# A change to a kernel

A Trainium2 kernel in Tile. Each change is traced through the code before it is run; then its result is given, and at the end why.

## The inputs

From the reference program:

~~~python
D_MODEL = 2048
BATCH = 1
SEQ = 512
DEPTH = 1
RG_WIDTH = D_MODEL // 2
RG_BLOCKS = 16
RG_BLOCK_DIM = RG_WIDTH // RG_BLOCKS
RG_CONV = 4
RG_C = 8.0
ATTN_HEADS = 8
ATTN_HEAD_DIM = 64
ATTN_V_DIM = 2 * ATTN_HEAD_DIM
ATTN_QK_WIDTH = ATTN_HEADS * 2 * ATTN_HEAD_DIM
ATTN_WIDTH = ATTN_HEADS * ATTN_V_DIM
MIX_WIDTH = RG_WIDTH + ATTN_WIDTH
IN_WIDTH = 2 * RG_WIDTH + 2 * ATTN_QK_WIDTH + ATTN_WIDTH
IN_SPLITS = (RG_WIDTH, 2 * RG_WIDTH, 2 * RG_WIDTH + ATTN_QK_WIDTH, 2 * RG_WIDTH + 2 * ATTN_QK_WIDTH)
D_FF = 5632
FFN_CONV = 3
Q_BLOCK = 128
DEEPNORM_ALPHA = (2.0 * DEPTH) ** 0.25
DEEPNORM_BETA = (8.0 * DEPTH) ** -0.25
LN_EPS = 1e-5
RMS_EPS = 1e-5
kernel_name = "hymba_rglru_diffattn_alibi_convffn_deepnorm"
_drawn_inputs = setup_inputs
def setup_inputs(seed: int = 0) -> dict:
    key = jax.random.key(seed)
    ks = jax.random.split(key, 24)
    f32 = jnp.float32
    nrm = lambda k, shape, s: jax.random.normal(k, shape, f32) * s
    a0 = jax.random.uniform(ks[9], (DEPTH, RG_WIDTH), f32, minval=0.9, maxval=0.999)
    return {
        "x": jax.random.normal(ks[0], (BATCH, SEQ, D_MODEL), f32),
        "w_in": nrm(ks[1], (DEPTH, D_MODEL, IN_WIDTH), D_MODEL ** -0.5),
        "rg_conv_w": nrm(ks[2], (DEPTH, RG_CONV, RG_WIDTH), RG_CONV ** -0.5),
        "rg_conv_b": nrm(ks[3], (DEPTH, RG_WIDTH), 0.01),
        "rg_gate_a_w": nrm(ks[4], (DEPTH, RG_BLOCKS, RG_BLOCK_DIM, RG_BLOCK_DIM), RG_BLOCK_DIM ** -0.5),
        "rg_gate_a_b": nrm(ks[5], (DEPTH, RG_WIDTH), 0.01),
        "rg_gate_x_w": nrm(ks[6], (DEPTH, RG_BLOCKS, RG_BLOCK_DIM, RG_BLOCK_DIM), RG_BLOCK_DIM ** -0.5),
        "rg_gate_x_b": nrm(ks[7], (DEPTH, RG_WIDTH), 0.01),
        "rg_lambda": jnp.log(a0) - jnp.log1p(-a0),
        "lam_q1": nrm(ks[10], (DEPTH, ATTN_HEAD_DIM), 0.1),
        "lam_k1": nrm(ks[11], (DEPTH, ATTN_HEAD_DIM), 0.1),
        "lam_q2": nrm(ks[12], (DEPTH, ATTN_HEAD_DIM), 0.1),
        "lam_k2": nrm(ks[13], (DEPTH, ATTN_HEAD_DIM), 0.1),
        "subln_g": 1.0 + nrm(ks[14], (DEPTH, ATTN_V_DIM), 0.02),
        "w_out": nrm(ks[15], (DEPTH, MIX_WIDTH, D_MODEL), MIX_WIDTH ** -0.5 * DEEPNORM_BETA),
        "ln_mix_g": 1.0 + nrm(ks[16], (DEPTH, D_MODEL), 0.02),
        "ln_mix_b": nrm(ks[17], (DEPTH, D_MODEL), 0.02),
        "w_up": nrm(ks[18], (DEPTH, D_MODEL, 2 * D_FF), D_MODEL ** -0.5),
        "ffn_conv_w": nrm(ks[19], (DEPTH, FFN_CONV, 2 * D_FF), FFN_CONV ** -0.5),
        "ffn_conv_b": nrm(ks[20], (DEPTH, 2 * D_FF), 0.01),
        "w_down": nrm(ks[21], (DEPTH, D_FF, D_MODEL), D_FF ** -0.5 * DEEPNORM_BETA),
        "ln_ffn_g": 1.0 + nrm(ks[22], (DEPTH, D_MODEL), 0.02),
        "ln_ffn_b": nrm(ks[23], (DEPTH, D_MODEL), 0.02),
    }
def setup_inputs(seed=0):
    import zlib
    import numpy as np
    out = dict(_drawn_inputs(seed))
    spreads = {}
    factors = {'rg_conv_b': 23.838,
     'rg_gate_a_b': 200.0,
     'rg_gate_x_b': 187.259,
     'lam_q1': 8.0,
     'subln_g': 8.0,
     'ln_mix_g': 2.768,
     'ln_mix_b': 2.697,
     'ffn_conv_b': 8.0,
     'ln_ffn_g': 22.619,
     'ln_ffn_b': 23.016,
     'rg_gate_a_w': 3.454}
    for name, (base, spread) in spreads.items():
        noise = np.random.default_rng([zlib.crc32(name.encode()), seed]).standard_normal(out[name].shape)
        drawn = base * np.exp(spread * noise) if base else spread * noise
        out[name] = __import__('jax').numpy.asarray(drawn.astype(out[name].dtype))
    for name, factor in factors.items():
        out[name] = (out[name] * factor).astype(out[name].dtype)
    return out
~~~

## The kernel

This version passes the check below.

~~~python
import math
from contextlib import ExitStack
import concourse.bass as bass
import concourse.tile as tile
from concourse import mybir
from concourse._compat import with_exitstack
from concourse.bass_utils import run_bass_kernel_spmd as _run
from concourse.masks import make_identity
F32 = mybir.dt.float32
F32R = mybir.dt.float32r
AF = mybir.ActivationFunctionType
ALU = mybir.AluOpType
PSUM = bass.MemoryType.PSUM
P = 128
S = 512
D = 2048
KT = D // P
RG = 1024
RGT = RG // P
H = 8
DH = 64
QB = S // P
DFF = 5632
FT = DFF // P
CHUNKS = [20, 20, 4]
ALPHA = 2.0 ** 0.25
LN_EPS = 1e-5
RMS_EPS = 1e-5
LAM_INIT = 0.8 - 0.6 * math.exp(-0.3 * 0)
NEG = -3.4028234663852886e38
C_CONVW = 0
C_CONVB = C_CONVW + RGT * 4
C_BA = C_CONVB + RGT
C_BX = C_BA + RGT
C_LAM = C_BX + RGT
C_SUB = C_LAM + RGT
C_G1 = C_SUB + 1
C_B1 = C_G1 + KT
C_G2 = C_B1 + KT
C_B2 = C_G2 + KT
C_FW = C_B2 + KT
C_FB = C_FW + 2 * FT * 3
C_LQ = C_FB + 2 * FT
NC_ = C_LQ + 4 * DH
A_BUFS = 60
T_BUFS = 12
RAW_BUFS = 3
RAW_UP = 5
W_BUFS = 3
TK = 0.65
LAG = 5.0
WARM = 7
HALF = S // 2
AHEAD = 5
PLAN = [
    ("v", 0), ("qk", 0), ("x", 0), ("x", 1), ("rec", 0), ("qk", 1), ("g", 0), ("g", 1),
    ("qk", 2), ("x", 2), ("x", 3), ("rec", 1), ("qk", 3), ("g", 2), ("g", 3),
    ("v", 1), ("qk", 4), ("x", 4), ("x", 5), ("rec", 2), ("qk", 5), ("x", 6), ("x", 7),
    ("rec", 3), ("qk", 6), ("qk", 7), ("g", 4), ("g", 5), ("g", 6), ("g", 7),
]
PLAIN = 4
PRODUCTS = ["p1", "p5", "p6", "p2", "p7", "p3", "p4"]
POOL_DT = [2, 5, 8, 11, 14]
DVE_DT = [3, 7, 11, 15]
ORDER = [8, 9, 10, 11, 12, 13, 0, 1, 2, 3, 4, 5, 14, 15, 6, 7]
def f32(ap):
    return ap.bitcast(F32)
@with_exitstack
def trunk_kernel(ctx, tc, xT, w_qkg, w_v, gate_w, w_out0, w_out, w_up0, w_up, w_down, consts, out):
    nc = tc.nc
    const = ctx.enter_context(tc.tile_pool(name="const", bufs=1))
    wp = ctx.enter_context(tc.tile_pool(name="wp", bufs=1))
    act = ctx.enter_context(tc.tile_pool(name="act", bufs=1))
    tmp = ctx.enter_context(tc.tile_pool(name="tmp", bufs=1))
    early = ctx.enter_context(ExitStack())
    rawp = early.enter_context(tc.tile_pool(name="rawp", bufs=1))
    att = early.enter_context(tc.tile_pool(name="att", bufs=1))
    dram = ctx.enter_context(tc.tile_pool(name="dram", bufs=1, space=bass.MemoryType.DRAM))
    psum = ctx.enter_context(tc.tile_pool(name="psum", bufs=1, space=PSUM))
    def bank():
        return psum.tile([P, S], F32, tag="ps", bufs=8, name="ps")
    def a_tile(dt=F32R, name="a"):
        return act.tile([P, S], dt, tag="a", bufs=A_BUFS, name=name)
    def t_tile(dt=F32, name="t"):
        return tmp.tile([P, S], dt, tag="t", bufs=T_BUFS, name=name)
    def small(n, name="sm"):
        return tmp.tile([P, n], F32, tag="sm", bufs=16, name=name, padded_shape=[P, 8])
    def split(src, hi=None, lo=None, mk=a_tile):
        hi = mk(F32R, "hi") if hi is None else hi
        lo = mk(F32R, "lo") if lo is None else lo
        nc.scalar.activation(hi, src, AF.Copy)
        nc.vector.tensor_tensor(lo, src, f32(hi), ALU.subtract)
        return hi, lo
    def mm3(ps, w, x, first, last, onto=False):
        for n, (a, b) in enumerate(((w[0], x[0]), (w[0], x[1]), (w[1], x[0]))):
            nc.tensor.matmul(
                ps, a, b, start=first and n == 0, stop=last and n == 2, skip_group_check=onto
            )
    def mm2(ps, w, x, first, last, onto=False):
        n = ps.shape[-1] // 2
        steps = [(ps, w[0], x), (ps[:, :n], w[1], x[:, :n])]
        for k, (o, a, b) in enumerate(reversed(steps) if last else steps):
            nc.tensor.matmul(
                o, a, b, start=first and k == 0, stop=last and k == 1, skip_group_check=onto
            )
    clock = [0.0]
    side = []
    def spawn(gen, delay):
        side.append([clock[0] + delay, gen])
    def tick(us):
        clock[0] += us
        for task in list(side):
            while task[0] <= clock[0]:
                try:
                    task[0] = clock[0] + next(task[1])
                except StopIteration:
                    side.remove(task)
                    break
    class Weights:
        def __init__(self):
            self.srcs, self.raws, self.parts = [], [], []
            self.pool, self.bufs, self.hold = rawp, RAW_BUFS, False
        def push(self, srcs, keep=False):
            self.srcs.extend((src, keep) for src in srcs)
        def push_tile(self, w, keep=False):
            self.push([w[:, n * 1024 : (n + 1) * 1024] for n in range(2)], keep)
        def raw(self):
            return self.pool.tile([P, 1024], F32, tag="raw", bufs=self.bufs, name="raw")
        def pair(self):
            return [
                wp.tile([P, 1024], F32R, tag=f"w{z}", bufs=W_BUFS, name=f"w{z}") for z in ("hi", "lo")
            ]
        def load(self, upto=RAW_BUFS):
            while self.srcs and len(self.raws) < upto and not self.hold:
                raw = self.raw()
                src, keep = self.srcs.pop(0)
                n = src.shape[-1]
                nc.sync.dma_start(raw[:, :n], src)
                self.raws.append((raw, n, keep))
        def split(self):
            raw, n, keep = self.raws.pop(0)
            halves = []
            if not keep:
                pair = self.pair()
            for i in range(n // 512):
                c = slice(i * 512, (i + 1) * 512)
                to = [None, None] if keep else [z[:, c] for z in pair]
                halves.append(split(raw[:, c], *to))
            self.parts.append(halves)
        def take(self):
            self.load()
            while self.raws and len(self.parts) < 2:
                self.split()
                self.load()
            return self.parts.pop(0)
    W = Weights()
    cst = const.tile([P, NC_], F32, name="cst")
    def col(i, n=1):
        return cst[:, i : i + n]
    ident = const.tile([P, P], F32, name="ident")
    ones = const.tile([P, P], F32, name="ones")
    ones_r = const.tile([P, P], F32R, name="ones_r")
    eps_ln = const.tile([P, 1], F32, name="eps_ln")
    eps_rms = const.tile([P, 1], F32, name="eps_rms")
    ndist = const.tile([P, S + P], F32, name="ndist")
    nlam = const.tile([P, 1], F32, name="nlam")
    subg = const.tile([P, 1], F32, name="subg")
    c8 = const.tile([P, RGT], F32, name="c8")
    nc8 = const.tile([P, RGT], F32, name="nc8")
    def constants():
        make_identity(nc, ident)
        nc.vector.memset(ones, 1.0)
        nc.vector.tensor_copy(ones_r, ones)
        nc.vector.memset(eps_ln, LN_EPS)
        nc.vector.memset(eps_rms, RMS_EPS)
        ndi = t_tile(mybir.dt.int32, "ndi")
        nc.gpsimd.iota(ndi, pattern=[[1, S]], base=-(S - P), channel_multiplier=-1)
        nc.gpsimd.tensor_copy(ndist[:, :S], ndi)
        nc.gpsimd.memset(ndist[:, S:], NEG)
        nc.gpsimd.affine_select(
            out=ndist[:, S - P : S],
            in_=ndist[:, S - P : S],
            compare_op=ALU.is_ge,
            fill=NEG,
            base=0,
            pattern=[[-1, P]],
            channel_multiplier=1,
        )
        lam_p = small(2, "lam_p")
        lprod = t_tile(F32, "lprod")
        for i in range(2):
            o = C_LQ + 2 * i * DH
            nc.vector.tensor_tensor(
                lprod[:, i * DH : (i + 1) * DH], col(o, DH), col(o + DH, DH), ALU.mult
            )
            nc.vector.reduce_sum(
                lam_p[:, i : i + 1], lprod[:, i * DH : (i + 1) * DH], axis=mybir.AxisListType.X
            )
        lam_e = small(2, "lam_e")
        nc.scalar.activation(lam_e, lam_p, AF.Exp)
        nc.vector.tensor_tensor(nlam, lam_e[:, 1:2], lam_e[:, 0:1], ALU.subtract)
        nc.vector.tensor_scalar_add(nlam, nlam, -LAM_INIT)
        nc.vector.tensor_scalar_mul(subg, col(C_SUB), 1.0 - LAM_INIT)
        lam = col(C_LAM, RGT)
        labs = small(RGT, "labs")
        nc.scalar.activation(labs, lam, AF.Abs)
        u = small(RGT, "u")
        nc.scalar.activation(u, labs, AF.Exp, scale=-1.0)
        den = small(RGT, "den")
        nc.vector.tensor_scalar_add(den, u, 2.0)
        nc.vector.reciprocal(den, den)
        s_ = small(RGT, "s")
        nc.vector.tensor_tensor(s_, u, den, ALU.mult)
        s2 = small(RGT, "s2")
        nc.vector.tensor_tensor(s2, s_, s_, ALU.mult)
        poly = small(RGT, "poly")
        nc.vector.memset(poly, 1.0 / 19.0)
        for k in range(17, 0, -2):
            nc.vector.tensor_tensor(poly, poly, s2, ALU.mult)
            nc.vector.tensor_scalar_add(poly, poly, 1.0 / k)
        nc.vector.tensor_tensor(poly, poly, s_, ALU.mult)
        lmin = small(RGT, "lmin")
        nc.vector.tensor_scalar(lmin, lam, 0.0, 8.0, ALU.min, ALU.mult)
        nc.vector.scalar_tensor_tensor(c8, poly, -16.0, lmin, ALU.mult, ALU.add)
        nc.vector.tensor_scalar_mul(nc8, c8, -1.0)
    mix = [None] * KT
    x = [None] * KT
    warm = t_tile(F32R, "warm")
    nc.vector.memset(f32(warm), 0.0)
    wps = bank()
    for _ in range(WARM):
        nc.tensor.matmul(wps, warm[:, :P], warm, start=True, stop=True)
    vt = [None] * QB
    def load_x(kt):
        if kt < KT:
            x[kt] = t_tile(F32, "xraw")
            nc.sync.dma_start(x[kt], xT[kt])
    def v_proj(n):
        pv = [bank() for _ in range(QB)]
        if n == 0:
            load_x(0)
            W.load(1)
            load_x(1)
            W.load(2)
            load_x(2)
            load_x(3)
            W.load(3)
        for unit in range(KT // 2):
            if n == 0:
                x[2 * unit] = split(x[2 * unit])
            parts = W.take()
            if n + unit == 0:
                parts += W.take()
            if n == 0:
                x[2 * unit + 1] = split(x[2 * unit + 1])
                load_x(2 * unit + 4)
                load_x(2 * unit + 5)
            for i in range(2):
                kt = 2 * unit + i
                for tt in range(QB):
                    xs = [z[:, tt * P : (tt + 1) * P] for z in x[kt]]
                    mm3(pv[tt], xs, parts[i], kt == 0, kt == KT - 1)
                tick(4 * TK)
            if n == 0 and unit == 0:
                nc.sync.dma_start(cst, consts)
            if n == 0 and unit == 4:
                constants()
        for tt in range(QB):
            vt[tt] = split(pv[tt])
    def proj():
        ps = bank()
        for half in range(2):
            parts = W.take()
            for kk in range(8):
                kt = half * 8 + kk
                hi, lo = parts[kk // 4]
                c = slice((kk % 4) * P, (kk % 4 + 1) * P)
                mm3(ps, (hi[:, c], lo[:, c]), x[kt], kt == 0, kt == KT - 1)
                if kt < KT - 1:
                    tick(TK)
        return ps
    def attention(h, q, k, v):
        bias = att.tile([P, S + P], F32, tag="bias", bufs=1, name="bias")
        nc.gpsimd.tensor_scalar(
            bias, ndist, float(2.0 ** (-8.0 * (h + 1) / H)), 0.0, ALU.mult, ALU.add
        )
        def scores(qb):
            L = max((qb + 1) * P, 256)
            off = (QB - 1 - qb) * P
            mx = small(2, "mx")
            sc = []
            for c in range(2):
                ps = bank()
                qs = q[c][:, qb * P : (qb + 1) * P]
                nc.tensor.matmul(ps[:, :L], qs, k[c][:, :L], start=True, stop=False)
                nc.tensor.matmul(ps[:, :L], qs, k[2 + c][:, :L], start=False, stop=True)
                s = t_tile(F32, "s")
                nc.vector.tensor_tensor_reduce(
                    s[:, :L], ps[:, :L], bias[:, off : off + L], scale=1.0, scalar=NEG,
                    op0=ALU.add, op1=ALU.max, accum_out=mx[:, c : c + 1],
                )
                sc.append(s)
            nmx = small(2, "nmx")
            nc.vector.tensor_scalar_mul(nmx, mx, -1.0)
            den = small(2, "den")
            for c in range(2):
                nc.scalar.activation(
                    sc[c][:, :L], sc[c][:, :L], AF.Exp, bias=nmx[:, c : c + 1],
                    accum_out=den[:, c : c + 1],
                )
            rec = small(2, "rec")
            nc.vector.reciprocal(rec, den)
            nc.vector.tensor_tensor(rec[:, 1:2], rec[:, 1:2], nlam, ALU.mult)
            L = (qb + 1) * P
            nc.vector.tensor_scalar_mul(sc[0][:, :L], sc[0][:, :L], rec[:, 0:1])
            nc.vector.scalar_tensor_tensor(
                sc[0][:, :L], sc[1][:, :L], rec[:, 1:2], sc[0][:, :L], ALU.mult, ALU.add
            )
            return sc[0]
        def turn(qb, w, wt):
            pt = bank()
            for kb in range(qb + 1):
                nc.tensor.transpose(
                    pt[:, kb * P : (kb + 1) * P], w[:, kb * P : (kb + 1) * P], ident
                )
            src = pt[:, : (qb + 1) * P].rearrange("p (b q) -> p b q", q=P)
            dst = slice((qb % 2) * P, (qb % 2 + 1) * P)
            hi, lo = (z[:, : qb + 1, dst] for z in wt)
            nc.scalar.activation(hi, src, AF.Copy)
            nc.vector.tensor_tensor(lo, src, f32(hi), ALU.subtract)
        def pair(pr):
            n = 2 * (pr + 1)
            return [
                att.tile([P, n, 2 * P], F32R, tag=f"wt{pr}", bufs=2, name="wt") for _ in range(2)
            ]
        def values(po, pr, wt):
            n = 2 * (pr + 1)
            for kb in range(n):
                vs = [z[:, (h % 4) * P : (h % 4 + 1) * P] for z in v[kb]]
                mm3(
                    po[:, pr * 2 * P : (pr + 1) * 2 * P], vs, [z[:, kb, :] for z in wt],
                    kb == 0, kb == n - 1,
                )
        po = None
        prev = scores(0)
        yield LAG
        for pr in range(2):
            wt = pair(pr)
            for z in wt:
                nc.gpsimd.memset(f32(z[:, 2 * pr + 1, :P]), 0.0)
            cur = scores(2 * pr + 1)
            turn(2 * pr, prev, wt)
            yield LAG
            if pr == 0:
                prev = scores(2)
            turn(2 * pr + 1, cur, wt)
            yield LAG
            if pr == 0:
                po = bank()
            values(po, pr, wt)
        sq = t_tile(F32, "sq")
        nc.scalar.activation(sq, po, AF.Square)
        sqs = split(sq, mk=t_tile)
        yield 4.0
        pss = bank()
        for i in range(2):
            nc.tensor.matmul(pss, ones_r, sqs[i], start=i == 0, stop=i == 1)
        rs = t_tile(F32, "rs")
        nc.scalar.activation(rs, pss, AF.Sqrt, scale=1.0 / P, bias=eps_rms)
        nc.vector.reciprocal(rs, rs)
        o = a_tile(F32, "mix")
        nc.vector.scalar_tensor_tensor(o, po, subg, rs, ALU.mult, ALU.mult)
        mix[RGT + h] = o
    def rg_in(j):
        ps = proj()
        uu = t_tile(F32, "uu")
        nc.scalar.activation(
            uu, ps, AF.Identity, scale=col(C_CONVW + 4 * j + 3), bias=col(C_CONVB + j)
        )
        for t in range(1, 4):
            nc.vector.scalar_tensor_tensor(
                uu[:, t:], ps[:, : S - t], col(C_CONVW + 4 * j + 3 - t), uu[:, t:],
                ALU.mult, ALU.add,
            )
        return uu, split(uu, mk=t_tile)
    def recurrence(j0, us, w):
        hi, lo = w
        gates = []
        for i, (uu, s) in enumerate(us):
            for g in range(2):
                c = slice((2 * i + g) * P, (2 * i + g + 1) * P)
                pg = bank()
                mm3(pg, (hi[:, c], lo[:, c]), s, True, True)
                gt = t_tile(F32, "gt")
                nc.scalar.activation(gt, pg, AF.Sigmoid, bias=col((C_BA, C_BX)[g] + j0 + i))
                gates.append(gt)
        ms, as_ = [], []
        for i in range(2):
            j, r = j0 + i, gates[2 * i]
            a = t_tile(F32, "a")
            nc.scalar.activation(a, r, AF.Exp, scale=c8[:, j : j + 1])
            nc.scalar.activation(r, r, AF.Tanh, scale=nc8[:, j : j + 1])
            as_.append(a)
        for i in range(2):
            uu, ig, r, a = us[i][0], gates[2 * i + 1], gates[2 * i], as_[i]
            nc.gpsimd.tensor_tensor(ig, ig, uu, ALU.mult)
            m = t_tile(F32, "m")
            nc.vector.tensor_tensor(m, a, a, ALU.mult)
            nc.vector.scalar_tensor_tensor(m, m, 1.0, r, ALU.add, ALU.mult)
            ms.append(m)
        for m in ms:
            nc.scalar.activation(m, m, AF.Sqrt)
        for i in range(2):
            nc.vector.tensor_tensor(ms[i], ms[i], gates[2 * i + 1], ALU.mult)
            hh = a_tile(F32, "hh")
            nc.vector.tensor_tensor_scan(hh, as_[i], ms[i], 0.0, ALU.mult, ALU.add)
            mix[j0 + i] = hh
        yield 0.0
    def rg_gate(j):
        ps = proj()
        g = t_tile(F32, "gg")
        nc.scalar.activation(g, ps, AF.Gelu_apprx_tanh)
        nc.vector.tensor_tensor(mix[j], mix[j], g, ALU.mult)
    def qk_of(h):
        comp = [slice(0, DH), slice(DH, P)]
        ps = proj()
        q = [a_tile(F32R, "q") for _ in range(2)]
        for c in range(2):
            own, other = comp[c], comp[1 - c]
            nc.scalar.activation(q[c][own], ps[own], AF.Copy, scale=DH**-0.5)
            nc.vector.scalar_tensor_tensor(
                q[c][other], ps[own], DH**-0.5, f32(q[c][own]), ALU.mult, ALU.subtract
            )
        ps = proj()
        k = [a_tile(F32R, "k") for _ in range(4)]
        for c in range(2):
            nc.gpsimd.memset(f32(k[2 + c][comp[1 - c]]), 0.0)
        for c in range(2):
            own, other = comp[c], comp[1 - c]
            split(ps[own], k[c][own], k[2 + c][own])
            nc.scalar.activation(k[c][other], ps[own], AF.Copy)
        spawn(attention(h, q, k, list(vt)), 6.5)
    for kind, i in PLAN:
        if kind == "v":
            if i == 0:
                W.push([w_v[0, 0, :, :512], w_v[0, 0, :, 512:]])
            W.push([w_v[i, u] for u in range(1 - i, KT // 2)])
        elif kind == "rec":
            W.push([gate_w[i]], keep=True)
        else:
            t = {"qk": 2 * i, "x": 2 * H + i, "g": 2 * H + RGT + i}[kind]
            for n in range(2 if kind == "qk" else 1):
                W.push_tile(w_qkg[t + n])
    W.push([w_out0[u] for u in range(KT // 4)])
    for dt in range(KT - 2):
        W.push_tile(w_out[dt], keep=dt == KT - 4)
    W.push([w_up0[u] for u in range(KT // 2)], keep=True)
    for i in range(2, PLAIN):
        for g in range(2):
            W.push_tile(w_up[2 * (i - 2) + g])
    ms = [None] * KT
    def split_mix():
        for i, f in enumerate(ORDER):
            while mix[f] is None:
                yield TK
            ms[i] = split(mix[f])
            yield 2 * TK
    us = {}
    for kind, i in PLAN:
        if kind == "v":
            v_proj(i)
        elif kind == "qk":
            qk_of(i)
        elif kind == "x":
            us[i] = rg_in(i)
        elif kind == "rec":
            spawn(recurrence(2 * i, [us.pop(2 * i), us.pop(2 * i + 1)], W.take()[0]), 4.0)
        else:
            if i == RGT - 2:
                spawn(split_mix(), 0.0)
            rg_gate(i)
        tick(TK)
    class Norm:
        def __init__(self):
            self.zs, self.qs = t_tile(F32, "zs"), t_tile(F32, "qs")
            self.m, self.r = t_tile(F32, "mean"), t_tile(F32, "rstd")
            self.ps = {}
        def shift(self, y):
            pc = bank()
            nc.tensor.matmul(pc, ones, y, start=True, stop=True)
            self.c = t_tile(F32, "shift")
            nc.scalar.activation(self.c, pc, AF.Copy, scale=1.0 / P)
        def add(self, j, y, tok=slice(0, S), eng=nc.gpsimd):
            zs, qs = self.zs[:, tok], self.qs[:, tok]
            if j == 0:
                nc.scalar.activation(qs, y, AF.Square)
                eng.tensor_copy(zs, y)
            else:
                sq = t_tile(F32, "sq")[:, tok]
                nc.scalar.activation(sq, y, AF.Square)
                (nc.vector if j == KT - 2 else eng).tensor_tensor(zs, zs, y, ALU.add)
                eng = nc.vector if j == KT - 2 else nc.gpsimd
                eng.tensor_tensor(qs, qs, sq, ALU.add)
        def sums(self, z, q, tok, first):
            if first:
                self.ps[tok.start] = bank()
            for i, t in enumerate((z, q)):
                nc.tensor.matmul(
                    self.ps[tok.start][:, i * HALF : (i + 1) * HALF], ones, t,
                    start=first and i == 0, stop=not first and i == 1,
                )
        def presum(self, tok):
            self.sums(self.zs[:, tok], self.qs[:, tok], tok, True)
        def last(self, y, tok):
            sq = t_tile(F32, "sq")[:, tok]
            nc.scalar.activation(sq, y, AF.Square)
            self.sums(y, sq, tok, False)
            ps = self.ps.pop(tok.start)
            m, r = self.m[:, tok], self.r[:, tok]
            nc.scalar.activation(r, ps[:, :HALF], AF.Square, scale=1.0 / D)
            nc.vector.tensor_scalar_mul(m, ps[:, :HALF], 1.0 / D)
            nc.vector.scalar_tensor_tensor(r, ps[:, HALF:], 1.0 / D, r, ALU.mult, ALU.subtract)
            nc.scalar.activation(r, r, AF.Sqrt, bias=eps_ln)
            nc.vector.reciprocal(r, r)
        def apply(self, y, tok, sub=nc.vector, mul=nc.vector):
            sub.tensor_tensor(y, y, self.m[:, tok], ALU.subtract)
            mul.tensor_tensor(y, y, self.r[:, tok], ALU.mult)
    halves = [slice(0, HALF), slice(HALF, S)]
    norm = Norm()
    ys, xrs, wl = [], [], []
    def residual(dt, ps):
        y = a_tile(F32, "y")
        nc.vector.scalar_tensor_tensor(y, xrs.pop(0), ALPHA, ps, ALU.mult, ALU.add)
        if dt == 0:
            norm.shift(y)
        nc.vector.tensor_tensor(y, y, norm.c, ALU.subtract)
        ys.append(y)
        norm.add(dt, y)
    for dt in range(KT):
        if dt == 3:
            W.hold = True
        if W.hold and not W.raws:
            assert not side
            early.close()
            W.pool = ctx.enter_context(tc.tile_pool(name="rawu", bufs=1))
            W.bufs, W.hold = RAW_UP, False
            W.load()
        xr = t_tile(F32, "xr")
        nc.sync.dma_start(xr, xT[dt])
        xrs.append(xr)
        if dt == 0:
            continue
        if dt == 1:
            pair = [bank(), bank()]
            for u in range(KT // 4):
                parts = W.take()
                for kk in range(4):
                    i = 4 * u + kk
                    tick(2 * TK)
                    assert ms[i] is not None
                    hi, lo = parts[kk // 2]
                    for o in range(2):
                        c = slice((kk % 2 * 2 + o) * P, (kk % 2 * 2 + o + 1) * P)
                        mm3(pair[o], (hi[:, c], lo[:, c]), ms[i], i == 0, i == KT - 1)
            for o in range(2):
                residual(o, pair[o])
            continue
        if dt >= KT - 2:
            wl.append([W.take(), W.take()])
            ys.append(a_tile(F32, "y"))
            continue
        ps = bank()
        for n in range(2):
            parts = W.take()
            for kk in range(8):
                i = n * 8 + kk
                hi, lo = parts[kk // 4]
                c = slice((kk % 4) * P, (kk % 4 + 1) * P)
                mm3(ps, (hi[:, c], lo[:, c]), ms[i], i == 0, i == KT - 1)
        residual(dt, ps)
    for tok in halves:
        for dt in range(KT - 2, KT):
            ps = bank()
            for i in range(KT):
                hi, lo = wl[dt - KT + 2][i // 8][i % 8 // 4]
                c = slice((i % 4) * P, (i % 4 + 1) * P)
                mm3(ps[:, tok], (hi[:, c], lo[:, c]), [z[:, tok] for z in ms[i]], i == 0, i == KT - 1)
                if dt == KT - 1 and i == 11:
                    norm.presum(tok)
            y = ys[dt][:, tok]
            nc.vector.scalar_tensor_tensor(
                y, xrs[dt - KT + 2][:, tok], ALPHA, ps[:, tok], ALU.mult, ALU.add
            )
            nc.vector.tensor_tensor(y, y, norm.c[:, tok], ALU.subtract)
            if dt < KT - 1:
                norm.add(dt, y, tok)
            else:
                norm.last(y, tok)
    x1 = [[None, None] for _ in range(KT)]
    x1d = dram.tile([KT, P, S], F32, name="x1d")
    hidd = dram.tile([FT, P, S], F32, name="hidd")
    ks = [k for j in range(KT // 2) for k in (j, j + KT // 2)]
    pu = [bank() for _ in range(4)]
    wu = [None] * KT
    def sides(z):
        return z[:, :HALF], z[:, HALF:]
    def up_first(n, tok):
        kt, h = ks[n], int(tok.start > 0)
        if wu[n] is None:
            wu[n : n + 2] = W.take()
        x1[kt][h] = a_tile(F32R, "x1")
        y = ys[kt][:, tok]
        norm.apply(y, tok, nc.gpsimd if h and n > 1 else nc.vector)
        nc.scalar.activation(y, y, AF.Identity, scale=col(C_G1 + kt), bias=col(C_B1 + kt))
        xs = split(y, *sides(x1[kt][h]))
        hi, lo = wu[n]
        for t in range(4):
            c = slice(t * P, (t + 1) * P)
            mm3(pu[t][:, tok], (hi[:, c], lo[:, c]), xs, n + h == 0, n == KT - 1 and h == 1)
        if h and n % 2:
            for k in (ks[n - 1], kt):
                nc.sync.dma_start(x1d[k], ys[k])
    for n in range(KT + AHEAD):
        if n < KT:
            up_first(n, halves[0])
        if n >= AHEAD:
            up_first(n - AHEAD, halves[1])
    form = {}
    def forms(j):
        a, b = ys[j], ys[j + KT // 2]
        sub = nc.gpsimd.tensor_tensor
        t14, t23 = t_tile(F32, "t14"), t_tile(F32, "t23")
        (t1, t4), (t2, t3) = sides(t14), sides(t23)
        (b11, b12), (b21, b22) = sides(a), sides(b)
        sub(t1, b12, b11, ALU.subtract)
        sub(t2, t1, b22, ALU.subtract)
        sub(t4, t2, b21, ALU.add)
        sub(t3, b22, b12, ALU.subtract)
        form["p1", j], form["p2", j] = x1[j][0], x1[j + KT // 2][0]
        form["p3", j] = x1[j + KT // 2][1]
        for name, t in (("p5", t1), ("p4", t4)):
            z = form[name, j] = a_tile(F32R, "hl")
            hi, lo = sides(z)
            nc.scalar.activation(hi, t, AF.Copy, scale=-1.0)
            nc.vector.scalar_tensor_tensor(lo, t, -1.0, f32(hi), ALU.mult, ALU.subtract)
        for name, t in (("p6", t2), ("p7", t3)):
            form[name, j] = a_tile(F32R, "hl")
            split(t, *sides(form[name, j]))
    def conv(t, src, ti, *ds):
        for d in ds:
            nc.vector.scalar_tensor_tensor(
                t[:, d:], src[:, : S - d], col(C_FW + 3 * ti + 2 - d), t[:, d:], ALU.mult, ALU.add
            )
    def tap(src, ti):
        t = t_tile(F32, "cv")
        nc.scalar.activation(t, src, AF.Identity, scale=col(C_FW + 3 * ti + 2), bias=col(C_FB + ti))
        return t
    def activate(i, pss):
        g, u = [tap(ps, 2 * i + n) for n, ps in enumerate(pss)]
        conv(g, pss[0], 2 * i, 1, 2)
        conv(u, pss[1], 2 * i + 1, 1, 2)
        nc.scalar.activation(g, g, AF.Gelu_apprx_tanh)
        nc.vector.tensor_tensor(g, g, u, ALU.mult)
        nc.sync.dma_start(hidd[i], g)
    class Pair:
        def __init__(self, i):
            self.i, self.raw, self.w = i, {}, {}
        def load(self, *names):
            for name in names:
                g, n = {"r21": (1, 0), "r22": (1, 1), "r11": (0, 0), "r12": (0, 1)}[name]
                raw = self.raw[name] = W.raw()
                nc.sync.dma_start(raw, w_up[2 * (self.i - 2) + g][:, n * 1024 : (n + 1) * 1024])
        def onto(self, name, src):
            g, n = src
            nc.gpsimd.dma_start(
                self.raw[name], w_up[2 * (self.i - 2) + g][:, n * 1024 : (n + 1) * 1024],
                accum_op=ALU.add,
            )
        def split(self, name, raw):
            self.w[name] = split(self.raw[raw], *W.pair())
        def before(self, at):
            add = nc.vector.tensor_tensor
            if at == -6:
                self.load("r21")
                self.onto("r21", (1, 1))
            elif at == -4:
                self.load("r11", "r12")
            elif at == -2:
                self.split("p1", "r11")
                s2 = self.raw["s2"] = W.raw()
                add(s2, self.raw["r21"], self.raw["r11"], ALU.add)
                self.onto("r11", (1, 0))
            elif at == -1:
                self.split("p5", "r21")
            elif at == 0:
                self.load("r22")
                self.split("p6", "s2")
            elif at == 1:
                self.split("p2", "r12")
            elif at == 2:
                add(self.raw["s2"], self.raw["s2"], self.raw["r12"], ALU.add)
                self.split("p7", "r11")
            elif at == 3:
                self.split("p3", "s2")
            elif at == 4:
                self.split("p4", "r22")
        def product(self, at):
            if at == 0:
                self.x, self.y, self.z = bank(), bank(), bank()
            name = PRODUCTS[at]
            ps = {"p5": self.y, "p3": self.y, "p2": self.z}.get(name, self.x)
            new = name in ("p1", "p5", "p2")
            hi, lo = self.w.pop(name)
            n = KT // 2
            for j in range(n):
                c = slice(j * P, (j + 1) * P)
                mm2(ps, (hi[:, c], lo[:, c]), form[name, j], new and j == 0, j == n - 1, not new)
        def early(self, at):
            two = lambda z: z.rearrange("p (z t) -> p z t", z=2)
            copy, add = nc.scalar.activation, nc.vector.tensor_tensor
            a, b = slice(0, HALF), slice(HALF, S)
            x, y, z = [two(k) for k in (self.x, self.y, self.z)]
            if at == 1:
                self.cg = W.pool.tile([P, 2 * S], F32, tag="c", bufs=3, name="cg")
                self.g2 = two(self.cg)
                copy(self.g2[:, :, a], x, AF.Copy)
            elif at == 2:
                self.p5 = two(t_tile(F32, "p5"))
                copy(self.p5, y, AF.Copy)
            elif at == 3:
                copy(self.g2[:, :, b], x, AF.Copy)
            elif at == 4:
                add(self.g2[:, :, a], self.g2[:, :, a], z, ALU.add)
            elif at == 5:
                self.cu = W.pool.tile([P, 2 * S], F32, tag="c", bufs=3, name="cu")
                self.u2 = two(self.cu)
                copy(self.u2[:, :, b], x, AF.Copy, scale=-1.0)
            elif at == 6:
                add(self.g2[:, :, b], self.g2[:, :, b], y, ALU.add)
                nc.gpsimd.dma_start(self.cg[:, :S], self.cg[:, S:], accum_op=ALU.add)
                add(self.u2[:, :, b], self.u2[:, :, b], self.p5, ALU.subtract)
            elif at == 7:
                copy(self.u2[:, :, a], x, AF.Copy, scale=-1.0)
                nc.gpsimd.dma_start(self.cu[:, :S], self.cu[:, S:], accum_op=ALU.add)
        def late(self, at):
            if at == 8:
                self.g = tap(self.cg[:, :S], 2 * self.i)
            elif at == 9:
                conv(self.g, self.cg, 2 * self.i, 1)
            elif at == 10:
                conv(self.g, self.cg, 2 * self.i, 2)
                self.u = tap(self.cu[:, :S], 2 * self.i + 1)
            elif at == 11:
                conv(self.u, self.cu, 2 * self.i + 1, 1)
                nc.scalar.activation(self.g, self.g, AF.Gelu_apprx_tanh)
            elif at == 13:
                conv(self.u, self.cu, 2 * self.i + 1, 2)
            elif at == 14:
                nc.vector.tensor_tensor(self.g, self.g, self.u, ALU.mult)
            elif at == 15:
                nc.sync.dma_start(hidd[self.i], self.g)
    pairs = [Pair(i) for i in range(PLAIN, FT)]
    NP = len(PRODUCTS)
    def step(k, what, *reach):
        for n, pair in enumerate(pairs):
            if k - NP * n in range(*reach):
                getattr(pair, what)(k - NP * n)
    activate(0, pu[:2])
    activate(1, pu[2:])
    j = 0
    for i in range(2, PLAIN):
        pss = []
        for g in range(2):
            ps = bank()
            for half in range(2):
                parts = W.take()
                left = 4 * (PLAIN - i) - 2 * g - half
                if left <= 6:
                    step(-left, "before", -6, 5)
                for kk in range(8):
                    kt = half * 8 + kk
                    hi, lo = parts[kk // 4]
                    c = slice((kk % 4) * P, (kk % 4 + 1) * P)
                    for h, tok in enumerate(halves):
                        mm3(
                            ps[:, tok], (hi[:, c], lo[:, c]), sides(x1[kt][h]),
                            kt + h == 0, kt == KT - 1 and h == 1,
                        )
                forms(j)
                j += 1
            pss.append(ps)
        activate(i, pss)
    W.push([w_down[n] for n in range(sum(CHUNKS[:-1]) * 2)])
    W.push([w_down[n] for n in range(sum(CHUNKS[:-1]) * 2, FT * 2)], keep=True)
    hid = {}
    def ready(upto):
        for i in range(len(hid), min(upto, FT)):
            t = t_tile(F32, "hid")
            nc.sync.dma_start(t, hidd[i])
            hid[i] = split(t)
    last = NP * len(pairs)
    for k in range(last):
        step(k, "early", 1, 8)
        step(k, "before", -6, 5)
        step(k, "late", 8, 16)
        step(k, "product", 0, NP)
        ready({last - 5: 4, last - 3: 12, last - 2: 16}.get(k, 0))
        if k == last - 4:
            W.load()
    for k in range(last, last + 9):
        step(k, "early", 1, 8)
        step(k, "late", 8, 16)
    def down_blocks():
        while True:
            for hi, lo in W.take():
                for n in range(4):
                    c = slice(n * P, (n + 1) * P)
                    yield hi[:, c], lo[:, c]
    acc, wd = [], down_blocks()
    norm2 = Norm()
    at = 0
    for c, n in enumerate(CHUNKS[:-1]):
        ready(at + n)
        for dt in range(KT):
            if c == 0:
                acc.append(a_tile(F32, "acc"))
                nc.sync.dma_start(acc[dt], x1d[dt])
            ps = bank()
            for kk in range(n):
                mm3(ps, next(wd), hid[at + kk], kk == 0, kk == n - 1)
                if dt == KT - 1 and kk:
                    ready(at + n + kk)
            nc.vector.scalar_tensor_tensor(
                acc[dt], acc[dt], 1.0 if c else ALPHA, ps, ALU.mult, ALU.add
            )
            if c == len(CHUNKS) - 2:
                if dt == 3:
                    norm2.shift(acc[0])
                for d in range(4) if dt == 3 else [dt] if dt > 3 else []:
                    nc.gpsimd.tensor_tensor(acc[d], acc[d], norm2.c, ALU.subtract)
        at += n
    CH = CHUNKS[-1]
    ready(FT)
    hs = [hid[FT - CH + k] for k in range(CH)]
    def finish(tok, dp):
        o = t_tile(F32, "o")
        for i in range(2):
            dt = 2 * dp + i
            y = acc[dt][:, tok]
            norm2.apply(y, tok, *[nc.gpsimd if dt in POOL_DT else nc.vector] * 2)
            oi, g, b = o[:, i * HALF : (i + 1) * HALF], col(C_G2 + dt), col(C_B2 + dt)
            if dt in DVE_DT:
                nc.vector.tensor_scalar(oi, y, g, b, ALU.mult, ALU.add)
            else:
                nc.scalar.activation(oi, y, AF.Identity, scale=g, bias=b)
        nc.sync.dma_start(out[:, 2 * dp : 2 * dp + 2, tok], o.rearrange("p (i t) -> p i t", i=2))
    wd = []
    for tok in halves:
        for dt in range(KT):
            if len(wd) <= dt:
                wd.extend(W.take())
            hi, lo = wd[dt]
            ps = bank()[:, tok]
            for kk in range(CH):
                cc = slice(kk * P, (kk + 1) * P)
                mm3(ps, (hi[:, cc], lo[:, cc]), [z[:, tok] for z in hs[kk]], kk == 0, kk == CH - 1)
            if dt == KT - 1:
                norm2.presum(tok)
            y = acc[dt][:, tok]
            nc.vector.tensor_tensor(y, y, ps, ALU.add)
            if dt < KT - 1:
                norm2.add(dt, y, tok, nc.vector)
            else:
                norm2.last(y, tok)
            if tok.start and dt % 2:
                finish(halves[0], dt // 2)
    for dp in range(KT // 2):
        finish(halves[1], dp)
_INS = ["xT", "w_qkg", "w_v", "gate_w", "w_out0", "w_out", "w_up0", "w_up", "w_down", "consts"]
def _layout(inputs):
    import numpy as np
    g = {k: np.asarray(v) for k, v in inputs.items()}
    f = np.float32
    def tiles(w, cols):
        k = w.shape[0] // P
        w = w.reshape(k, P, -1, P)
        return np.ascontiguousarray(w.transpose(2, 1, 0, 3)[cols]).reshape(len(cols), P, k * P)
    a = {}
    a["xT"] = np.ascontiguousarray(g["x"][0].T).reshape(KT, P, S)
    w = g["w_in"][0]
    rgx, rgg = list(range(0, 8)), list(range(8, 16))
    qk = [t for h in range(H) for t in (16 + h, 24 + h)]
    a["w_qkg"] = tiles(w, qk + rgx + rgg)
    wv = w[:, 4096:].reshape(KT // 2, 2, P, 2, 512)
    a["w_v"] = np.ascontiguousarray(wv.transpose(3, 0, 2, 1, 4)).reshape(2, KT // 2, P, 1024)
    gw = np.zeros((RGT // 2, P, 2, 2, P), f)
    for i, n in enumerate(("rg_gate_a_w", "rg_gate_x_w")):
        b = g[n][0].reshape(RGT // 2, 2, 2, 64, 64)
        gw[:, :64, :, i, :64] = b[:, :, 0].transpose(0, 2, 1, 3)
        gw[:, 64:, :, i, 64:] = b[:, :, 1].transpose(0, 2, 1, 3)
    a["gate_w"] = gw.reshape(RGT // 2, P, 4 * P)
    wo = g["w_out"][0].reshape(KT, P, D)[ORDER].reshape(D, D)
    a["w_out"] = tiles(wo, list(range(2, KT)))
    w = wo.reshape(KT // 4, 4, P, KT, P)[:, :, :, :2]
    a["w_out0"] = np.ascontiguousarray(w.transpose(0, 2, 1, 3, 4)).reshape(KT // 4, P, 1024)
    up = [t for i in range(FT) for t in (i, FT + i)]
    a["w_up"] = tiles(g["w_up"][0], up[4:])
    w = g["w_up"][0].reshape(2, KT // 2, P, 2 * FT, P)[:, :, :, up[:4]]
    a["w_up0"] = np.ascontiguousarray(w.transpose(1, 2, 0, 3, 4)).reshape(KT // 2, P, 1024)
    wd = g["w_down"][0].reshape(FT, P, KT, P)
    parts, at = [], 0
    for n in CHUNKS:
        w = wd[at : at + n].transpose(1, 2, 0, 3).reshape(P, -1, 1024)
        parts.append(w.transpose(1, 0, 2))
        at += n
    a["w_down"] = np.ascontiguousarray(np.concatenate(parts))
    c = np.zeros((P, NC_), f)
    def put(at, v):
        c[:, at : at + v.shape[1]] = v
    put(C_CONVW, g["rg_conv_w"][0].reshape(4, RGT, P).transpose(2, 1, 0).reshape(P, -1))
    for at, n in ((C_CONVB, "rg_conv_b"), (C_BA, "rg_gate_a_b"), (C_BX, "rg_gate_x_b"),
                  (C_LAM, "rg_lambda"), (C_SUB, "subln_g"), (C_G1, "ln_mix_g"),
                  (C_B1, "ln_mix_b"), (C_G2, "ln_ffn_g"), (C_B2, "ln_ffn_b")):
        put(at, g[n][0].reshape(-1, P).T)
    fw = g["ffn_conv_w"][0].reshape(3, 2 * FT, P)[:, up]
    put(C_FW, fw.transpose(2, 1, 0).reshape(P, -1))
    put(C_FB, g["ffn_conv_b"][0].reshape(2 * FT, P)[up].T)
    for i, n in enumerate(("lam_q1", "lam_k1", "lam_q2", "lam_k2")):
        put(C_LQ + i * DH, np.broadcast_to(g[n][0], (P, DH)))
    a["consts"] = c
    return a
def build(arrays):
    import concourse.bacc as bacc
    nc = bacc.Bacc("TRN2", target_bir_lowering=False, num_devices=1)
    args = [
        nc.dram_tensor(f"in_{n}", arrays[n].shape, F32, kind="ExternalInput").ap() for n in _INS
    ]
    args.append(nc.dram_tensor("out", (P, KT, S), F32, kind="ExternalOutput").ap())
    with tile.TileContext(nc) as tc:
        trunk_kernel(tc, *args)
    return nc
def kernel(**inputs):
    import numpy as np
    arrays = _layout(inputs)
    nc = build(arrays)
    r = _run(nc, [{f"in_{n}": arrays[n] for n in _INS}], core_ids=[0])
    got = r.results[0]["out"]
    return np.ascontiguousarray(got.transpose(1, 0, 2).reshape(D, S).T)[None]
~~~

## The check

Each version is built for the chip and then run in the instruction-level simulator with its race detector on. The run must end, and the outputs must be finite and agree with the reference within bounds. A version can fail by a data race, a semaphore race, a deadlock, NaN or inf, wrong values, a read of memory that it has not written, or a refusal by the build. The simulator fills memory that was never written with NaN and refuses most reads of bytes that still belong to an earlier tile. Tile gives a tile its slot at its first write; tiles of one tag take their slots in the order in which the code first writes them, while other ready work may be reordered; a deadlock over slots is found when the kernel is built. The race detector takes semaphore waits and drains, with what follows from them, as order. Queue order serves between TensorE's matmuls and transposes, except in the row-tile case below; on another engine it does not order a compute instruction's write after an earlier compute instruction's read, whatever the distance. It also counts as data races, when nothing orders them, two engines on one PSUM bank and 32-partition quadrant, reads included; two matmuls from different row tiles of one tiling mode into one bank and quadrant; and two Pool instructions in which different Q7 cores both read or both write the same 16 partitions, the cores being counted from each operand's start partition. A wait on an engine's compute instruction covers its earlier compute instructions. Most reads of SBUF or PSUM bytes last written under another tensor's name are refused, padding included.

## Change 1, to the kernel above

~~~diff
--- before.py
+++ after.py
@@ -42,10 +42,10 @@
 C_FB = C_FW + 2 * FT * 3
 C_LQ = C_FB + 2 * FT
 NC_ = C_LQ + 4 * DH
-A_BUFS = 60
+A_BUFS = 56
 T_BUFS = 12
 RAW_BUFS = 3
-RAW_UP = 5
+RAW_UP = 6
 W_BUFS = 3
 TK = 0.65
 LAG = 5.0
@@ -266,7 +266,8 @@
             if n == 0 and unit == 4:
                 constants()
         for tt in range(QB):
-            vt[tt] = split(pv[tt])
+            vl = att.tile([P, S], F32R, tag="vl", bufs=6, name="vl")
+            vt[tt] = split(pv[tt], lo=vl)
     def proj():
         ps = bank()
         for half in range(2):
@@ -721,7 +722,7 @@
             a, b = slice(0, HALF), slice(HALF, S)
             x, y, z = [two(k) for k in (self.x, self.y, self.z)]
             if at == 1:
-                self.cg = W.pool.tile([P, 2 * S], F32, tag="c", bufs=3, name="cg")
+                self.cg = W.pool.tile([P, 2 * S], F32, tag="c", bufs=4, name="cg")
                 self.g2 = two(self.cg)
                 copy(self.g2[:, :, a], x, AF.Copy)
             elif at == 2:
@@ -732,7 +733,7 @@
             elif at == 4:
                 add(self.g2[:, :, a], self.g2[:, :, a], z, ALU.add)
             elif at == 5:
-                self.cu = W.pool.tile([P, 2 * S], F32, tag="c", bufs=3, name="cu")
+                self.cu = W.pool.tile([P, 2 * S], F32, tag="c", bufs=4, name="cu")
                 self.u2 = two(self.cu)
                 copy(self.u2[:, :, b], x, AF.Copy, scale=-1.0)
             elif at == 6:
@@ -743,21 +744,22 @@
                 copy(self.u2[:, :, a], x, AF.Copy, scale=-1.0)
                 nc.gpsimd.dma_start(self.cu[:, :S], self.cu[:, S:], accum_op=ALU.add)
         def late(self, at):
-            if at == 8:
+            if at == 10:
                 self.g = tap(self.cg[:, :S], 2 * self.i)
-            elif at == 9:
                 conv(self.g, self.cg, 2 * self.i, 1)
-            elif at == 10:
+            elif at == 11:
                 conv(self.g, self.cg, 2 * self.i, 2)
-                self.u = tap(self.cu[:, :S], 2 * self.i + 1)
-            elif at == 11:
-                conv(self.u, self.cu, 2 * self.i + 1, 1)
+            elif at == 12:
                 nc.scalar.activation(self.g, self.g, AF.Gelu_apprx_tanh)
             elif at == 13:
+                self.u = tap(self.cu[:, :S], 2 * self.i + 1)
+            elif at == 14:
+                conv(self.u, self.cu, 2 * self.i + 1, 1)
+            elif at == 15:
                 conv(self.u, self.cu, 2 * self.i + 1, 2)
-            elif at == 14:
+            elif at == 17:
                 nc.vector.tensor_tensor(self.g, self.g, self.u, ALU.mult)
-            elif at == 15:
+            elif at == 18:
                 nc.sync.dma_start(hidd[self.i], self.g)
     pairs = [Pair(i) for i in range(PLAIN, FT)]
     NP = len(PRODUCTS)
@@ -802,14 +804,14 @@
     for k in range(last):
         step(k, "early", 1, 8)
         step(k, "before", -6, 5)
-        step(k, "late", 8, 16)
+        step(k, "late", 10, 19)
         step(k, "product", 0, NP)
         ready({last - 5: 4, last - 3: 12, last - 2: 16}.get(k, 0))
         if k == last - 4:
             W.load()
-    for k in range(last, last + 9):
+    for k in range(last, last + 12):
         step(k, "early", 1, 8)
-        step(k, "late", 8, 16)
+        step(k, "late", 10, 19)
     def down_blocks():
         while True:
             for hi, lo in W.take():
~~~

### Trace

**Step 1. Hunks in order.**
- `A_BUFS` 60→56: tag `a` of pool `act` loses four 2048-byte slots.
- `RAW_UP` 5→6: tag `raw` in pool `rawu` gains one 4096-byte slot.
- `v_proj`: the low parts of `vt` move to a new tag `vl` in `att`, 6 slots of 2048 bytes, F32R.
- `early`: `cg` and `cu` share tag `c` with 4 slots in place of 3.
- `late`: actions move from 8..15 to 10..18, with tap and first conv merged at 10.
- Main loop: the reach of `late` becomes `10, 19`. The tail loop runs 12 trips in place of 9.

**Step 2. Does it fit?** The bytes per partition, padded to 32, are these.
- `const`: cst 737×4=2948→2976, three 512-byte tiles 1536, ndist 2560, six small tiles 192. Sum 7264.
- `wp`: 2×3×4096=24576. `act`: 56×2048=114688. `tmp`: 24576+512=25088.
- Base: 171616.
- Early: rawp 12288, bias 2560, wt0 4096, wt1 8192, vl 12288, giving 39424. Total 211040.
- Late: raw 6×4096=24576, c 4×4096=16384, giving 40960. Total 212576.

The Trainium skill's SBUF page gives 224 KiB less 16 KiB of scratch, about 208 KiB or 212992 bytes. Both totals are below it. The old late total was 179808+20480+12288, also 212576, so no growth at the peak.

**Step 3. Six `vl` slots for eight tiles?** `("v", 0)` writes four and `("v", 1)` four more, so its third needs a release from v0. The readers are `values` in heads 0 to 3. Head 3 is spawned at 6.5 after `("qk", 3)` and its `values(po, 1, wt)` falls about 31.5 after the spawn. Two gates tick 20.8 and `v_proj(1)` ticks 16×2.6=41.6 before its splits. Every v0 reader is therefore written before v1's splits, and none needs a `vl` tile. The operands are legal too: VectorE reads one PSUM input (`pv[tt]`) and SBUF, and writes SBUF. `vl` is fully written by `split` before use.

**Step 4. Tag `a` in the attention phase.** At the k tiles of head 7, live tiles are x 32, vt hi 4, hh 8, mix of heads 0..5 6, head 7's q and k 6, sum 56, once head 6's q and k are released. Their last readers are the `scores(3)` instructions of head 6, which take only `t`, `sm` and `ps` tiles and may be scheduled ahead of the blocked k writes. Head 6's `o` then waits for head 7's `scores(3)`, which also needs no `a` tile. It is tight, but it moves. During `split_mix`, the 32 x tiles are released by the projection of `g 7`, which needs weights and a bank only. That phase closes.

**Step 5. Tag `a` at the end of the output projection.** The question is how many tiles must be held at once there. `ms` holds 16 pairs, 32 tiles, all read by `mm3(ps[:, tok], ..., ms[i] ...)` up to tok 1, dt 15. `ys[0..13]` hold 14, read later by `up_first`. `W.push_tile(w_out[dt], keep=dt == KT - 4)` makes column tile 14 a kept one: 2 pushes × 2 halves × (hi, lo) = 8 tiles, held in `wl` until tok 1 of dt 14. The sum is 54.

Now the look-ahead. `take` runs `while self.raws and len(self.parts) < 2: self.split()` and then pops, which leaves one part.
- dt 14, take 1: splits 14b, pops 14a. Take 2: splits 15a, pops 14b.
- dt 15, take 1: splits 15b, pops 15a. Take 2: splits the next source, pops 15b.

The next source is `w_up0[0]`, pushed with `keep=True`. It takes `mk(F32R, "hi")` and `"lo"` from `a_tile` for two halves, 4 tiles. The sum is 58. Then `ys[14]` and `ys[15]` are first written in the halves loop, making 60, which is exactly the old `A_BUFS`.

With 56 slots, `w_up0[0]` gets its first hi and lo, and the second half's hi has none.

**Step 6. Can anything release a slot before that?** The candidates are followed one by one.
- `ys[0..13]`: read by `norm.apply` in `up_first`, after `norm.last`, which needs y 15.
- The `w_up0[0]` tiles: read only in `up_first`.
- `ms`: needs the tok 1, dt 15 matmuls.
- `wl[0]`: needs the tok 1, dt 14 matmuls. These write a `bank()`, not an `a` tile, so reordering might seem to save it.

The order of first writes of tag `ps` decides the last. It is: bank of tok 0 dt 14, bank of tok 0 dt 15, bank of `norm.presum(halves[0])`, bank of tok 1 dt 14. The presum matmul reads `self.zs[:, tok]`, which `norm.add(14, y, tok)` updates from `y = ys[14][:, tok]`. That y is written by `scalar_tensor_tensor` into `ys[14]`, an `a` tile first written after the four tiles of `w_up0[0]`. So the presum bank cannot be written, and tok 1 dt 14 cannot obtain its bank ahead of it.

The cycle is: second-half hi of `w_up0[0]` → a release of `wl[0]` → bank for tok 1 dt 14 → presum's bank → `zs` with y 14 → slot of `ys[14]` → the `w_up0[0]` tiles. Eight banks do not help, because order and not count blocks it.

**Step 7. Is the look-ahead really supplied?** `W.hold` is cleared once the raws drain after dt 3, and `load` then refills up to `RAW_BUFS` = 3, so `raws` is not empty at dt 15. The `w_up0` sources follow `w_out` directly in `srcs`. The hold cannot shift the parity, since each later take refills to two parts and pops one. The count of 58 stands.

**Step 8. The remaining places, briefly.** `c` tiles: cg at 1 and cu at 5, each 7 steps apart between pairs. cu is last read at 15, which is the next pair's 8 and the one after's 1. cg of pair n is last read at 11. At the cg allocation of pair n+2 (k=15), live are cu n, cg n+1, cu n+1 and the new one, four slots. `step` walks n upward and runs `early` before `late`, so that read of cu n follows the allocation, yet four slots hold it.

At a middle trip the pieces of `late` keep their order: tap and conv 1 at 10, conv 2 at 11, Gelu at 12, u at 13 to 15, product at 17, store at 18. The last pair starts at `last - 7`, so its 18 falls at k=`last + 11`, the final trip of `range(last, last + 12)`. But `ready` reads `hidd[i]` only for early i inside the loop, and hidd 43 comes much later in `down`. No store is lost.

**Step 9. Weighing.** The space sum, the `vl` ring, the `c` ring and the late schedule hold. The `a` ring does not: 58 tiles are needed before `ys[14]` can be written, against 56 slots, and every path to a release passes through `ys[14]`. This holds on any schedule that keeps first writes of one tag in order, and it is met while the kernel is built. The forecast is a deadlock over slots of tag `a` at the end of the output projection.

Verdict before the run: it deadlocks (chance of passing: 4 in 100).

### Result

The version deadlocked.

~~~text
DeadlockException: Deadlock detected!
Tile hi_5696 (needed by I-5698, InstActivation from kernel.py::91) is waiting for a slot of tag 'a' of pool 'act' (bufs=56); all of that tag's slots are held by hi_4353, hi_4404, hi_4417, hi_4445, hi_4458, hi_4474, hi_4514, hi_4527, hi_4556, hi_4569, hi_4582, hi_4610, hi_4620, hi_4630, hi_4640, hi_4658, hi_5620, hi_5624, hi_5663, hi_5667, hi_5692, lo_4354, lo_4405, lo_4418, lo_4446, lo_4459, lo_4475, lo_4515, lo_4528, lo_4557, lo_4570, lo_4583, lo_4611, lo_4621, lo_4631, lo_4641, lo_4659, lo_5621, lo_5625, lo_5664, lo_5668, lo_5693, y_4750, y_4759, y_4833, y_4903, y_4967, y_5060, y_5134, y_520 [cut]
Tile raw_6045 (needed by I-6046, InstDMACopy from kernel.py::138) is waiting for a slot of tag 'raw' (without tag= or offset=, a tile's tag is its name) of pool 'rawu' (bufs=6); all of that tag's slots are held by raw_5671, raw_5679, raw_5690, raw_5700, raw_5953, raw_5999.
If the tiles on a line above must be live at the same time, raise bufs= for their tag or give some of them another tag.
  line 947, in kernel: nc = build(arrays)
  line 941, in build: with tile.TileContext(nc) as tc:
~~~

## Trying a fix

Steps 5 and 6 found this fault: `hi_5696` is the second-half hi of `w_up0[0]`. The 56 holders include kept column tile 14, whose hi tiles are 5620, 5624, 5663 and 5667. The y names are cut. Keeping only its first half drops the need from 60 to 56.

~~~diff
--- before.py
+++ after.py
@@ -455,5 +455,6 @@
     W.push([w_out0[u] for u in range(KT // 4)])
     for dt in range(KT - 2):
-        W.push_tile(w_out[dt], keep=dt == KT - 4)
+        W.push([w_out[dt, :, :1024]], keep=dt == KT - 4)
+        W.push([w_out[dt, :, 1024:]])
     W.push([w_up0[u] for u in range(KT // 2)], keep=True)
     for i in range(2, PLAIN):
~~~

The second half of column tile 14 moves to `wp`, whose three pairs then hold it and both halves of tile 15. Tag `a` needs 32+14+4+4+2=56. `up_first` peaks near 55; `forms` ends at 24+32=56, its waiting tiles served by `x1[j][1]` releases that need no `a` tile; the down phase reaches 40+16 and 8+16+32. Space stays 212576 bytes. Having no spare slot is the main risk. Chance of passing: 86 in 100.

The patched version passed the check.

The run confirms that the patched version gets past the build and passes the check; it was not run on a chip. The patch cures the fault: the tiles that can be held at once there now number 56, and the whole change stays in place. The 60 and 56 of the try include `ys[15]`, which no release of `wl[0]` waits for, so they are peaks and each is one more than the least number of slots that lets this place go on. It gives up slack in `wp`, since all three pairs are held at the tail of the output projection and later splits wait for earlier releases. The forecast's other counts of `a` were not tested apart.

## Why change 1 failed

The deciding rule comes from the stated check: tiles of one tag are first written in the order in which the code writes them. So `ys[14]` cannot overtake the early split, although other ready work may move. Before the change, 60 slots held the 58 tiles and both last `y` tiles. The `raw_6045` line is likely a consequence of the stalled split.

On a chip. The build stops while the instructions are being ordered, so no program exists and nothing reaches a chip.

On a chip. The build stops while the instructions are being ordered, so no program exists and nothing reaches a chip.

The trace in hindsight. Steps 5 and 6 decided it: the count of tiles ahead of `ys[14]`, and the path through the presum bank that closes off every release. The run stopped at the tile that step 5 predicted. The byte totals 211040 and 212576, the ticks 31.5, 20.8 and 41.6, and the four live `c` tiles at k=15 recount the same. The patched version keeps 56 slots, the six `vl` slots and the later `late` schedule, so the tight point of step 4 and the conclusions of steps 3 and 8 hold in the check.

To carry over. When a ring is cut, count its live tiles at each peak, including those that a prefetching split takes ahead of need. Then see whether a tile first written later in that same tag must exist before any of them can be released.
